# A change to a kernel

A Trainium2 kernel in raw Bass. Each change is traced through the code before it is run; then its result is given, and at the end why.

## The inputs

From the reference program:

~~~python
D_MODEL = 1024
BATCH = 1
SEQ = 512
DEPTH = 2
N_MIXERS = 2
SSM_GROUP = 16
SSM_GROUPS = D_MODEL // SSM_GROUP
SSM_STATE = 64
CONV_WIDTH = 3
FFN_HIDDEN = ((8 * D_MODEL + 3 * 256 - 1) // (3 * 256)) * 256
N_SSM_LAYERS = (DEPTH + 1) // 2
N_CONV_LAYERS = DEPTH // 2
RMS_EPS = 1e-6
DT_MIN = 1e-3
DT_MAX = 1e-1
N_ATTN_LAYERS = (DEPTH + 1) // 2
N_HGRN_LAYERS = DEPTH // 2
ATTN_HEAD_DIM = 64
ATTN_HEADS = D_MODEL // ATTN_HEAD_DIM
DILATED_PATTERNS = ((128, 1), (512, 4), (2048, 16))
N_GROUPS = len(DILATED_PATTERNS)
ROPE_THETA = 10000.0
HGRN_EXPAND = 128
HGRN_HEADS = D_MODEL // HGRN_EXPAND
HGRN_DK = HGRN_EXPAND
HGRN_DV = D_MODEL // HGRN_HEADS
HGRN_CHUNK = 64
D_FF = 4 * D_MODEL
LN_EPS = 1e-5
DEEPNORM_ALPHA = (2 * DEPTH) ** 0.25
DEEPNORM_BETA = (8 * DEPTH) ** -0.25
F32 = jnp.float32
_drawn_inputs = setup_inputs
def setup_inputs(seed=0):
    out = dict(first_inputs(seed))
    for name, value in second_inputs(seed + 1).items():
        if name != "x":
            out[name + "_2"] = value
    return out
def setup_inputs(seed=0):
    import zlib
    import numpy as np
    out = dict(_drawn_inputs(seed))
    spreads = {}
    factors = {'norm1_g': 4.498,
     'norm2_g': 6.319,
     'b_ada': 2.91,
     'ssm_a_re': 64.0,
     'ssm_a_im': 47.384,
     'ssm_log_step': 55.64,
     'ssm_b_re': 64.0,
     'ssm_b_im': 64.0,
     'ssm_c_re': 64.0,
     'ssm_c_im': 64.0,
     'final_g': 2.819,
     'hgrn_norm_g_2': 24.077,
     'lb_logits_2': 8.0}
    for name, (base, spread) in spreads.items():
        noise = np.random.default_rng([zlib.crc32(name.encode()), seed]).standard_normal(out[name].shape)
        drawn = base * np.exp(spread * noise) if base else spread * noise
        out[name] = __import__('jax').numpy.asarray(drawn.astype(out[name].dtype))
    for name, factor in factors.items():
        out[name] = (out[name] * factor).astype(out[name].dtype)
    return out
~~~

## The kernel

This version passes the check below. Parts that the changes do not touch are left out, as marked.

~~~python
import itertools
import math
from contextlib import ExitStack
import numpy as np
from concourse import mybir
from concourse.alu_op_type import AluOpType as ALU
F32 = mybir.dt.float32
F32R = mybir.dt.float32r
BF16 = mybir.dt.bfloat16
I32 = mybir.dt.int32
ACT = mybir.ActivationFunctionType
AX = mybir.AxisListType
P = 128
D = 1024
T = 512
KT = D // P
# ... lines 17 to 19 left out
DFF_CHUNKS0 = (8, 8, 6)
# ... lines 21 to 23 left out
RMS_EPS, LN_EPS = 1e-6, 1e-5
# ... lines 25 to 34 left out
P_FFN_B = P_CONVO + 2
P_ATTN = P_FFN_B + 17
# ... lines 37 to 49 left out
HB = ((6, 0), (6, 0), (6, 4), (6, 4))
# ... lines 51 to 53 left out
LAST = {1: P_FFN_A - 1, 2: P_CONV - 1, 3: P_FFN_B - 1, 4: P_ATTN - 1, 5: P_FFN_C - 1, 6: P_HGRN - 1, 7: P_FFN_D - 1, 8: N_PAIRS - 1}
LN_INDEX = {5: 0, 6: 1, 7: 2, 8: 3}
def half(h):
    return slice(h * H2, (h + 1) * H2)
def first_halved(n):
    return 6 if n == 1 else 4
# ... lines 60 to 76 stand in the diff
    if P_CONV <= p < P_CONVO:
        return (4 * 384, 4 * 384)
    if P_ATTN <= p < P_ATTNO:
# ... lines 80 to 85 left out
def build(nc, xT, xU, cT, cC, adap, adaw, bada, norms, s5a, s5bc, s5d, wstream, convw, lnp, hgn, lbl,
          rot, masks, hmask, consts, jsel, gsel, out):
    with ExitStack() as ctx:
# ... lines 89 to 91 left out
        def sb(name, shape, dt=F32, c=ctx):
            return c.enter_context(nc.sbuf_tensor(name, shape, dt))
        X = sb("X", [P, KT, T])
        cst = sb("cst", [P, 3 * P + 4])
        ident, ones_d, ones_h = cst[:, 0:P], cst[:, P:2 * P], cst[:, 2 * P:3 * P]
        MODS = sb("MODS", [P, 96])
        NRM = sb("NRM", [P, 5, KT])
        AM = sb("AM", [P, 4, KT])
        LNP = sb("LNP", [P, 8, KT])
# ... lines 101 to 107 stand in the diff
        ada_land = [sb("ada_land" + str(i), [P, HALF], c=land) for i in range(4)]
        land.close()
        over = ExitStack()
# ... lines 111 to 118 left out
        PS = ctx.enter_context(nc.psum_tensor("PS", [P, 8, 512], F32))
# ... lines 120 to 131 left out
        BC = sb("BC", [P, 4, 32, 16], c=s5)
# ... lines 133 to 166 left out
        Hh = sb("Hh", [P, KT, T], F32R)
        Hl = sb("Hl", [P, KT, T], F32R)
# ... lines 169 to 172 left out
        WhA, WlA, QKb = [], [], []
# ... lines 174 to 177 left out
        tmp = sb("tmp", [P, 4, T])
        nv = sb("nv", [P, 3, T])
        mu = sb("mu", [P, T])
        SQA = nv[:, 1, :]
        at = ExitStack()
        ROT = tmp[:, 2:4, :]
        MK = sb("MK", [P, 4, 512], BF16, c=at)
        QK = sb("QK", [P, 6, T], c=at)
        V0 = sb("V0", [P, 6, P], c=at)
        V12 = sb("V12", [P, 4, 2 * P], c=at)
        QKT = ([QKb[x // 2][:, x % 2, :] for x in range(6)], [QK[:, x, :] for x in range(6)])
        swp = (mu, Rn)
        Pr = (nv[:, 0, :], sq[:, 0, :])
# ... lines 191 to 197 stand in the diff
        HST = sb("HST", [P, 2, 3, 4], c=hg)
        RST = sb("RST", [P, T], c=hg)
        HQ, HKD, HKE, HS0, HS1 = (sb(n, [P, T], c=hg) for n in ("HQ", "HKD", "HKE", "HS0", "HS1"))
        Hq = (HQ, sq[:, 1, :])
        Hkd = (HKD, tmp[:, 1, :])
        Hke = (HKE, tmp[:, 2, :])
        Hf = (HS1, nv[:, 0, :])
# ... lines 205 to 211 left out
        SS = (sb("SS", [P, 7, P], c=hg), nv[:, 0:2, :].rearrange("p a n -> p (a n)")[:, 0:7 * P].rearrange("p (c e) -> p c e", c=7))
# ... lines 213 to 225 left out
        late_in = sem("late_in")
# ... lines 227 to 233 left out
        acc_ready = sem("acc_ready")
        free_act = sem("free_act")
        free_dve = sem("free_dve")
        out_done = sem("out_done")
        v_ord = sem("v_ord")
        a_ord = sem("a_ord")
        nm_x = sem("nm_x")
        nm_sq = sem("nm_sq")
        nm_sa = sem("nm_sa")
        nm_mm = sem("nm_mm")
        nm_xs = sem("nm_xs")
        nm_mean = sem("nm_mean")
        nm_v = sem("nm_v")
        nm_r0 = sem("nm_r0")
        nm_t = sem("nm_t")
        nm_h = sem("nm_h")
        nm_l = sem("nm_l")
        nm_xb = sem("nm_xb")
        nm_m2, nm_ctr, nm_y = sem("nm_m2"), sem("nm_ctr"), sem("nm_y")
        acc_half = sem("acc_half")
# ... lines 254 to 256 left out
            def step(self, ins):
                ins.then_inc(self.s, 1)
                self.n += 1
            def sync(self):
                self.eng.wait_ge(self.s, self.n)
            def link(self, ins):
                self.step(ins)
                self.sync()
# ... lines 265 to 272 left out
        at_s = {n: sem("at_" + n) for n in (
# ... lines 274 to 279 left out
            "v0",
            "v",
            "s",
            "max",
            "p",
            "pn",
# ... lines 286 to 292 stand in the diff
            return a[:, 256 * f:256 * f + 256].rearrange("p (r b n) -> p r b n", r=2, b=4)
        def w_part(w, wa, p, h, n):
            if P_ATTN <= p < P_ATTNO:
                return wa[p % 2][:, h * n:(h + 1) * n]
            return w[:, p % 2, h * HALF:h * HALF + n]
        def w_high(p, h, n):
            return w_part(Wh, WhA, p, h, n)
        def w_low(p, h, n):
            return w_part(Wl, WlA, p, h, n)
        def attn_bank(un, i):
            return (11 * un + i) % 4
# ... lines 304 to 331 left out
        def by_class(a):
            return a.rearrange("p (r n) -> p n r", r=4)
# ... lines 334 to 340 left out
        def class_half(a, h):
            return a.rearrange("p (r n) -> p n r", r=4)[:, 64 * h:64 * h + 64, :]
        def class_columns(a, h):
            return a.rearrange("p (r n) -> p r n", r=4)[:, :, 64 * h:64 * h + 64]
# ... lines 345 to 423 left out
        def _(pe):
            mm = nc.tensor.matmul
            def norm_sums(n, h):
                ln, b, c = LN_INDEX.get(n), norm_bank(n, h), half(h)
                pe.wait_ge(nm_x, tiles_done(n, 7, h))
                if h == 0:
                    if ln is not None:
                        pe.wait_ge(nm_xs, 2 * ln + 1)
                        mm(PS[:, b + 1, c], ones_d, nv[:, 0, c], start=True, stop=True).then_inc(nm_mean, 1)
                    pe.wait_ge(nm_sa, square_adds_done(n, 7, 0))
                    mm(PS[:, b, c], ones_d, SQA[:, c], start=True, stop=True).then_inc(nm_mm, 1)
                    return
                pe.wait_ge(nm_sa, square_adds_done(n, 6, h))
                mm(PS[:, b, c], ones_d, SQA[:, c], start=True, stop=False)
                if ln is not None:
                    pe.wait_ge(nm_xs, 2 * ln + h + 1)
                    mm(PS[:, b + 1, c], ones_d, nv[:, 0, c], start=True, stop=False)
                    mm(PS[:, b + 1, c], ones_d, X[:, KT - 1, c], start=False, stop=True).then_inc(nm_mean, 1)
                pe.wait_ge(nm_sq, squares_done(n, 7, h))
                mm(PS[:, b, c], ones_d, sq[:, 1, c], start=False, stop=True).then_inc(nm_mm, 1)
# ... lines 444 to 610 left out
            def first_product(p, nt, n, lead):
# ... lines 612 to 629 left out
                for m in range(nt):
                    for k in range(lead, KT):
                        if m == 0:
                            pe.wait_ge(nm_l, normed_done(n, k, 1))
                        last = one(k, m, half(1))
                    last.then_inc(acc_ready, 1 if m < nt - 1 else 5 - nt)
            def after_hidden(first):
                return lambda k: pe.wait_ge(hid_l, first + k + 1)
            def swiglu(p0, n, name):
                h0 = HID[name]
                p, done = p0, 0
                for ci, tiles in enumerate(DFF_CHUNKS0):
                    for j in range(tiles // 2):
                        if ci == 0 and j == 0:
                            first_product(p, 4, n, 4)
                        else:
# ... lines 646 to 652 stand in the diff
                        p += 1
                    done += tiles
            def sq_relu(p0, n, name):
                h0 = HID[name]
                for ci in range(4):
                    for j in range(4):
                        p = p0 + 4 * ci + j
# ... lines 660 to 697 left out
            def attn_free(un, i):
# ... lines 699 to 707 left out
                elif i < 9:
                    pe.wait_ge(at_s["v"], 2 * un + i - 6)
                else:
                    pe.wait_ge(at_s["v0"], 2 * un + i - 8)
            def attn_k(p, m, bank, k):
                c0 = k * 384 + m * P
                o = PS[:, bank, :]
# ... lines 715 to 727 stand in the diff
                    pe.wait_ge(split_l, 2 * p + 2)
                attn_free(un, i)
                for k in range(KT):
                    last = attn_k(p, m, attn_bank(un, i), k)
                last.then_inc(acc_ready, 2 if m == 2 and i < 6 else 1)
            def attn_values(un, i):
                p = P_ATTN + 3 * un + 2
# ... lines 735 to 812 left out
            def outputs7(r):
                if r == 0:
                    pe.wait_ge(at_s["v"], 16)
                    pe.wait_ge(at_s["v0"], 16)
                    pe.wait_ge(at_s["otl"], 7)
# ... lines 818 to 821 left out
                for x in range(2):
                    for h in range(2):
                        one(h, V12[:, r, x * P:(x + 1) * P], 2 + x, 0, P, start=x == 0)
                for w, (lo, hi) in ((0, (0, 64)), (2, (64, 96)), (1, (96, P))):
                    for hf in range(2):
                        for h in range(2):
                            last = one(h, V0[:, 2 * w + hf, :], hf, lo, hi, stop=hf == 1)
                last.then_inc(at_s["o"], 1)
# ... lines 830 to 845 stand in the diff
                    for r in range(3):
                        attn_dense(un, 2 * r)
                        attn_dense(un, 2 * r + 1)
# ... lines 849 to 1053 left out
            for i in range(2):
                mm(centred(i), ones_d, twice(nv[:, 0, c]), start=True, stop=False)
                mm(centred(i), ident, X[:, 4 + 2 * i:6 + 2 * i, c], start=False, stop=True).then_inc(nm_ctr, 1)
        @block.scalar
        def _(act):
            o = Order(act, a_ord)
            A = nc.scalar.activation
            def squares(n, ks, h=None):
                c = slice(0, T) if h is None else half(h)
                for k in ks:
                    if n:
                        act.wait_ge(nm_x, tiles_done(n, k, h))
                    if n == 0 and k >= 2:
                        act.wait_ge(nm_mm, k - 1)
                    if n and k < 2:
# ... lines 1069 to 1075 stand in the diff
                o.link(A(nv[:, 1, c], nv[:, 2, c], ACT.Ln))
                A(Rn[:, c], nv[:, 1, c], ACT.Exp, scale=-0.5).then_inc(nm_r0, 1)
            def split(p, widths):
                s = p % 2
                for h in range(2):
                    act.wait_ge(raw_in[h], 16 * (2 + p + 1))
                    if h == 0 and p >= 2:
                        act.wait_ge(acc_ready, 4 * (p - 1))
                    nc.scalar.copy(w_high(p, h, widths[h]), raw[:, h, 0:widths[h]]).then_inc(split_h, 1)
            def split_half(p, h):
                act.wait_ge(raw_in[h], 16 * (2 + p + 1))
                if h == 0:
                    act.wait_ge(acc_ready, 4 * (p - 1))
                if p == P_ATTNO:
                    act.wait_ge(at_s["s"], 28)
                w = half_width(p)[h]
                nc.scalar.copy(w_high(p, h, w), raw[:, h, 0:w]).then_inc(split_h, 1)
            SECOND = {2: P_CONV + 1, 5: P_FFN_C + 1, 7: P_FFN_D + 1}
            def ahead(p):
                if p + 1 in SECOND.values():
                    split_half(p + 1, 1)
                elif p + 1 < N_PAIRS:
                    split(p + 1, half_width(p + 1))
            def normed(n, h, ks, shift):
# ... lines 1100 to 1108 stand in the diff
                            t = centred(0)[:, k - 4, :]
                        A(X[:, k, c], t, ACT.Identity, bias=shift(k), scale=LNP[:, 6, k:k + 1]).then_inc(nm_l, 1)
                        continue
                    A(Hh[:, k, c], t, ACT.Identity, bias=shift(k)).then_inc(nm_h, 1)
                    if n in LN_INDEX:
                        A(X[:, k, c], t, ACT.Identity, bias=shift(k)).then_inc(nm_xb, 1)
            def norm(n, shift=None):
                nc.scalar.preload_act_table_set("natural_log_exp_and_others")
                squares(n, range(4))
                squares(n, range(4, KT), 0)
                if n == 2:
                    act.wait_ge(s5_s["mods"], 2)
                rsqrt_estimate(n, 0)
                normed(n, 0, (0, 1), shift)
                squares(n, (4, 5), 1)
# ... lines 1124 to 1140 stand in the diff
                if n in LN_INDEX and n < 8:
                    act.wait_ge(nm_xb, 16 * (LN_INDEX[n] + 1))
            act.wait_ge(c_in, 16)
            A(csb[:, :, :], cs[:, :].rearrange("p (k o) -> p k o", o=1).broadcast_to([P, KT, 32]), ACT.Silu).then_inc(s5_s["cact"], 1)
# ... lines 1145 to 1148 left out
            A(PS[:, 0, 0:224], PH[:, :, :].rearrange("p k i -> p (k i)"), ACT.Sin).then_inc(s5_s["prm_a"], 1)
            A(SH[:, :, :], PH[:, :, :], ACT.Sin, scale=0.5).then_inc(s5_s["prm_a"], 1)
            nc.scalar.preload_act_table_set("natural_log_exp_and_others")
            squares(0, range(2, KT))
            act.wait_ge(nm_v, 1)
# ... lines 1154 to 1289 left out
            def up_pair(p, func, g0, nt):
                ahead(p)
                for m in range(nt):
# ... lines 1293 to 1296 left out
                    A(tmp[:, t % 4, :], PS[:, 4 * (p % 2) + m, :], func).then_inc(hid_t, 1)
                hc[0] += nt
                act_free(hc[0])
                for m in range(nt):
                    t = hc[1] + m
                    act.wait_ge(hid_f, 10 + t + 1)
                    nc.scalar.copy(Gh[:, g0 + m, :], tmp[:, t % 4, :]).then_inc(hid_h, 1)
                hc[1] += nt
            def down_pair(p):
                ahead(p)
                act.sem_inc(free_act, 1)
            def swiglu(p0):
                p = p0
                for tiles in DFF_CHUNKS0:
                    for j in range(tiles // 2):
# ... lines 1312 to 1319 stand in the diff
                p = P_CONV + j
                t = hc[1]
                ahead(p)
                act.wait_ge(acc_ready, 4 * p + 2)
                act.wait_ge(hid_l, t)
                A(tmp[:, 2, :], PS[:, 4 * (p % 2) + 1, :], ACT.Identity).then_inc(hid_t, 1)
# ... lines 1326 to 1328 left out
                nc.scalar.copy(Gh[:, j, :], tmp[:, 3, :]).then_inc(hid_h, 1)
                hc[1] += 1
                if j == 3:
                    act.wait_ge(lb_diff, 1)
                    o.link(A(LB[:, 3, :], LB[:, 2, :], ACT.Sigmoid, scale=-1.0))
                    A(LB[:, 2, :], LB[:, 2, :], ACT.Sigmoid).then_inc(lb_done, 1)
            for j in range(2):
# ... lines 1336 to 1345 stand in the diff
                    ins = nc.scalar.copy(swp[i % 2][32 * a:32 * a + 32, :], PS[32 * (a ^ 1):32 * (a ^ 1) + 32, attn_bank(un, i), :])
                ins.then_inc(at_s["swap"], 1)
            def attn_exp(un, r):
                for h in range(2):
                    act.wait_ge(at_s["max"], 8 * un + 2 * r + h + 1)
                    j = 2 * (r % 2) + h
                    A(Pr[h][:, :], Pr[h][:, :], ACT.Exp, bias=sm[:, 0, j:j + 1], scale=-1.0, accum_out=sm[:, 1, j:j + 1]).then_inc(at_s["p"], 1)
            def attn_pt(un, r):
                for h in range(2):
                    act.wait_ge(at_s["pt"], 8 * un + 2 * r + h + 1)
                    if un == 7:
                        act.wait_ge(at_s["o"], 7 + r)
                        nc.scalar.copy(PT7[h], PS[:, 4 + h, :]).then_inc(at_s["ptc"], 1)
# ... lines 1359 to 1361 left out
                    for part, c in ((PT0, 0), (PTX, 256)):
                        ins = nc.scalar.copy(part[h][:, :, r * P:(r + 1) * P], PS[:, 6 + h, c:c + 256].rearrange("p (x n) -> p x n", x=2))
                    ins.then_inc(at_s["ptc"], 1)
            def attn_v0t(un):
                act.wait_ge(acc_ready, 4 * (P_ATTN + 3 * un + 2) + 1)
                if un:
                    act.wait_ge(at_s["v0x"], 2 * un)
                for f in range(2):
                    nc.scalar.copy(by_block(V0T, f), by_class2(PS[:, attn_bank(un, 6), :], f)).then_inc(at_s["v0t"], 1)
            def attn_v12(un, i):
# ... lines 1372 to 1382 stand in the diff
                    if i == 0:
                        if un:
                            attn_v12(un - 1, 8)
                            attn_v0(un - 1)
                            act.sem_inc(free_act, 3)
                    elif i < 7:
# ... lines 1389 to 1507 left out
        def _(dve):
            o = Order(dve, v_ord)
            V_ = nc.vector
            TT, TS, STT = V_.tensor_tensor, V_.tensor_scalar, V_.scalar_tensor_tensor
# ... lines 1512 to 1518 left out
            def low_half(p, h):
                dve.wait_ge(split_h, 2 * p + h + 1)
                w = half_width(p)[h]
                TT(w_low(p, h, w), raw[:, h, 0:w], w_high(p, h, w).bitcast(F32), ALU.subtract).then_inc(split_l, 1)
            def ahead(p):
                if p + 1 < N_PAIRS:
                    low(p + 1, half_width(p + 1))
            def newton(r, v, a, b):
                link(TT(a, r, r, ALU.mult))
                link(STT(b, a, -0.5, v, ALU.mult, ALU.mult))
                link(STT(r, b, 1.5, r, ALU.add, ALU.mult))
# ... lines 1530 to 1698 left out
            sums, bias = PS[:, 4, 0:16].rearrange("p (j a) -> p j a", j=4), bada_s[:, 0:16].rearrange("p (a j) -> p j a", a=4)
# ... lines 1700 to 1725 left out
            def ada2(a):
# ... lines 1727 to 1732 left out
                for m in range(2):
                    w = (adah[:, a % 3, :] if a < ADA2_END[3] else adab[:, a % 2, :])[:, m * D:(m + 1) * D]
                    x = 2 * ADA2[a] + m
                    ins = STT(w, w, 1.0, (c_act1 if a < ADA2_END[3] else c_act2)[:, :], ALU.mult, ALU.mult, accum_out=MODS[:, x:x + 1])
# ... lines 1737 to 1790 left out
            NORM = {
# ... lines 1792 to 1800 left out
            def rstd(n, h, early=False):
                gain, bias, eps = NORM[n]
                ln, b, c = LN_INDEX.get(n), norm_bank(n, h), half(h)
                if ln is not None:
                    dve.wait_ge(nm_mean, 2 * ln + h + 1)
                    link(V_.tensor_copy(mu[:, c], PS[:, b + 1, c]))
                    link(STT(nv[:, 0, c], mu[:, c], -1.0, mu[:, c], ALU.mult, ALU.mult))
                    dve.wait_ge(nm_mm, 8 + halves_done(n, h))
                    STT(nv[:, 2, c], PS[:, b, c], eps, nv[:, 0, c], ALU.add, ALU.add).then_inc(nm_v, 1)
                    if n == 8:
                        for k in (0, 2):
                            step(TT(tmp[:, k:k + 2, c], X[:, k:k + 2, c], twice(mu[:, c]), ALU.subtract))
                    else:
                        for k in range(AHEAD):
                            step(TT(tmp[:, k % 4, c], X[:, k, c], mu[:, c], ALU.subtract))
                else:
                    dve.wait_ge(nm_mm, 8 + halves_done(n, h))
                    TS(nv[:, 2, c], PS[:, b, c], eps, None, ALU.add).then_inc(nm_v, 1)
                if not early:
                    rstd_end(n, h)
            def rstd_end(n, h):
                c = half(h)
                dve.wait_ge(nm_r0, 1 + halves_done(n, h))
                newton(Rn[:, c], nv[:, 2, c], nv[:, 0, c], nv[:, 1, c])
            def scaled(n, k, h):
                gain, bias, eps = NORM[n]
                c = half(h)
                t = tmp[:, k % 4, c]
                if n in LN_INDEX:
# ... lines 1830 to 1837 stand in the diff
                c = half(0)
                t = tmp[:, k % 4:k % 4 + 2, c]
                if k >= 4:
                    dve.wait_ge(nm_l, normed_done(8, k - 3, 0))
                    link(TT(t, X[:, k:k + 2, c], twice(mu[:, c]), ALU.subtract))
                TT(t, t, twice(Rn[:, c]), ALU.mult).then_inc(nm_t, 2)
            def last_half():
                b, c = norm_bank(8, 1), half(1)
                dve.wait_ge(nm_mm, 8 + halves_done(8, 1))
                dve.wait_ge(nm_m2, 1)
                STT(nv[:, 2, c], PS[:, b, c], LN_EPS, mu[:, c], ALU.add, ALU.subtract).then_inc(nm_v, 1)
                for k in (0, 2):
                    step(TT(tmp[:, k:k + 2, c], X[:, k:k + 2, c], twice(PS[:, b + 1, c]), ALU.add))
                dve.wait_ge(nm_r0, 1 + halves_done(8, 1))
                newton(Rn[:, c], nv[:, 2, c], mu[:, c], nv[:, 1, c])
                for k in (0, 2):
                    TT(tmp[:, k:k + 2, c], tmp[:, k:k + 2, c], twice(Rn[:, c]), ALU.mult).then_inc(nm_t, 2)
                for i in range(2):
                    dve.wait_ge(nm_ctr, i + 1)
                    ins = TT(centred(i), centred(i), twice(Rn[:, c]), ALU.mult)
                    if i == 0:
                        ins.then_inc(nm_t, 2)
                    else:
                        link(ins)
                for k in (6, 7):
                    TS(X[:, k, c], centred(1)[:, k - 6, :], LNP[:, 6, k:k + 1], LNP[:, 7, k:k + 1], ALU.mult, ALU.add).then_inc(nm_y, 1)
            def lowp(n, k, h):
                gain, bias, eps = NORM[n]
# ... lines 1866 to 1875 stand in the diff
                        if k % 2 == 0:
                            last_pair(k)
                        continue
                    if k == 0:
                        scaled(n, 0, h)
                    if k + 1 < KT:
                        scaled(n, k + 1, h)
                    lowp(n, k, h)
# ... lines 1884 to 1894 left out
            dve.wait_ge(nm_x, tiles_done(1, 7, 1))
            dve.sem_inc(free_dve, 1)
# ... lines 1897 to 1899 left out
            def last_down(p, n, add):
                ln = LN_INDEX.get(n)
                def tiles(k, h):
# ... lines 1903 to 1906 left out
                    if k == 4 and h == 0:
                        for x in range(1, 4):
                            add_square(n, x)
# ... lines 1910 to 1916 stand in the diff
                            dve.wait_ge(nm_x, tiles_done(n, x, h))
                            sync()
                            ins = TT(nv[:, 0, c], nv[:, 0, c], X[:, x, c], ALU.add)
                            if n == 8 and h == 1 and x == KT - 2:
                                link(ins)
                                STT(nv[:, 0, c], nv[:, 0, c], -1.0, X[:, KT - 1, c], ALU.mult, ALU.subtract).then_inc(nm_xs, 1)
                            elif x < KT - 1 - h:
                                step(ins)
                            else:
                                ins.then_inc(nm_xs, 1)
# ... lines 1927 to 1934 left out
                tiles(4, 0)
                tiles(6, 0)
                rstd(n, 0)
                normed(n, 0, (0, 1))
                tiles(4, 1)
                normed(n, 0, (2, 3))
# ... lines 1941 to 1962 stand in the diff
                TT(Gl[:, g, :], tmp[:, t % 4, :], Gh[:, g, :].bitcast(F32), ALU.subtract).then_inc(hid_l, 1)
            def up_swiglu(p, g0):
                ahead(p)
                for m in range(2):
                    t = hc[1] + m
                    dve.wait_ge(hid_t, hc[0] + m + 1)
                    dve.wait_ge(acc_ready, 4 * p + 3 + m)
                    TT(tmp[:, t % 4, :], PS[:, 4 * (p % 2) + 2 + m, :], tmp[:, t % 4, :], ALU.mult).then_inc(hid_f, 1)
                dve.wait_ge(hid_f, 10 + hc[1] + 2)
                dve.sem_inc(free_dve, 1)
# ... lines 1973 to 1976 left out
            def down(p, m0, add, final=None, ln=False, fetch=True):
                if fetch:
                    ahead(p)
                for m in range(4):
                    dve.wait_ge(acc_ready, 4 * p + m + 1)
                    ins = add(m0 + m, PS[:, 4 * (p % 2) + m, :], slice(0, T))
# ... lines 1983 to 1993 left out
                else:
                    dve.wait_ge(nm_x, tiles_done(final, m0 + 3, 0))
                dve.sem_inc(free_dve, 1)
            def gated(g2):
                return lambda k, ps, c: STT(X[:, k, c], ps, MODS[:, g2 + k:g2 + k + 1], X[:, k, c], ALU.mult, ALU.add)
            def swiglu(p0, g2, n):
                p = p0
                for tiles in DFF_CHUNKS0:
                    for j in range(tiles // 2):
# ... lines 2003 to 2005 left out
                            ada2(12 + 2 * (p - P_FFN_A) + 1)
                        if p == P_FFN_A + 1:
                            dve.wait_ge(ada2_used, 16)
# ... lines 2009 to 2014 stand in the diff
                                dve.wait_ge(ada2_used, len(ADA2))
                                link(TT(MODS[:, 48:96], MODS[:, 48:96], bada2[:, 32:80], ALU.add))
                                for i, c0 in ((2, 56), (3, 80)):
                                    link(STT(AM[:, i, :], MODS[:, c0:c0 + 8], 1.0, NRM[:, i, :], ALU.add, ALU.mult))
                                dve.sem_inc(s5_s["mods"], 1)
                            last_down(p, n, gated2(g2))
# ... lines 2021 to 2027 left out
                def add(k, ps, c):
                    for m in range(2):
                        STT(X[:, k + m, c], ps[:, m, :], MODS[:, g2 + k + m:g2 + k + m + 1], X[:, k + m, c], ALU.mult, ALU.add).then_inc(nm_x, 1)
# ... lines 2031 to 2040 left out
                def add(k, ps, c):
                    x = X[:, k:k + 2, c]
                    if n_xb:
                        dve.wait_ge(nm_xb, n_xb)
                    if first:
                        STT(x, x, ALPHA, ps, ALU.mult, ALU.add).then_inc(nm_x, 2)
                    else:
                        TT(x, x, ps, ALU.add).then_inc(nm_x, 2)
# ... lines 2049 to 2072 left out
            for j in range(8):
# ... lines 2074 to 2078 left out
                dve.wait_ge(acc_ready, 4 * p + 4)
# ... lines 2080 to 2083 left out
                TT(tmp[:, 3, :], tmp[:, 3, :], PS[:, 4 * s, :], ALU.mult).then_inc(hid_f, 1)
                dve.wait_ge(hid_f, 10 + t + 1)
                dve.sem_inc(free_dve, 1)
                dve.wait_ge(hid_h, t + 1)
                TT(Gl[:, j, :], tmp[:, 3, :], Gh[:, j, :].bitcast(F32), ALU.subtract).then_inc(hid_l, 1)
                hc[0] += 1
                hc[1] += 1
# ... lines 2091 to 2097 stand in the diff
                if i == 0 and un >= 2:
                    dve.wait_ge(at_s["s"], 4 * (un - 1))
                TT(tmp[:, 0, :], PS[:, attn_bank(un, i), :], ROT[:, 0, :], ALU.mult).then_inc(at_s["qf"], 1)
                TT(tmp[:, 1, :], swp[i % 2][:, :], ROT[:, 1, :], ALU.mult).then_inc(at_s["swf"], 1)
                dve.wait_ge(at_s["qf"], n)
                dve.wait_ge(at_s["swf"], n)
                if i == 1:
                    for f in range(2):
                        ins = TT(by_block(QKT[un % 2][1], f), by_class2(tmp[:, 0, :], f), by_class2(tmp[:, 1, :], f), ALU.add)
                        if f == 0:
                            step(ins)
                    ins.then_inc(at_s["qk"], 1)
                    sync()
                else:
                    TT(QKT[un % 2][i], tmp[:, 0, :], tmp[:, 1, :], ALU.add).then_inc(at_s["qk"], 1)
# ... lines 2113 to 2124 left out
            def attn_out(un, lo=0, hi=4, bank=6):
                dve.wait_ge(at_s["o"], un + 1 if un < 7 else 7 + hi)
# ... lines 2127 to 2129 left out
                ins = TT(Gl[:, un, :].rearrange("p (n r) -> p r n", r=4)[:, lo:hi, :], src, high.bitcast(F32), ALU.subtract)
                if hi == 4:
                    ins.then_inc(at_s["otl"], 1)
                else:
                    link(ins)
            for un in range(8):
                p = P_ATTN + 3 * un
                for i in range(9):
                    if un and i % 2 == 0 and i < 8:
# ... lines 2139 to 2144 stand in the diff
                        attn_out(un - 1)
                    if i % 3 < 2 and (un or i > 1):
                        low_half(p + i // 3 + 1, i % 3)
                dve.sem_inc(free_dve, 3 if un < 7 else 2)
# ... lines 2149 to 2155 left out
            dve.wait_ge(at_s["otl"], 8)
            dve.sem_inc(free_dve, 1)
# ... lines 2158 to 2195 left out
            def hg_states(un, h):
# ... lines 2197 to 2199 left out
                for c in range(1, 7):
                    ins = STT(SS[h][:, c, :], SS[h][:, c - 1, :], Heb[h][:, 64 * c + 63:64 * c + 64], PS[:, HB[un][h] + c % 2, (c // 2) * P:(c // 2) * P + P],
# ... lines 2202 to 2263 left out
        def _(pool):
            g_ = nc.gpsimd
            n = [0]
            def link(ins):
                ins.then_inc(pord, 1)
                n[0] += 1
                pool.wait_ge(pord, n[0])
            pord = sem("pool_ord")
            TTg = g_.tensor_tensor
            def step(ins):
                ins.then_inc(pord, 1)
                n[0] += 1
# ... lines 2276 to 2327 left out
            def s5_e(t):
# ... lines 2329 to 2333 left out
                cr, ci = BC[:, 2], BC[:, 3]
# ... lines 2335 to 2379 left out
def layout(x, c, norm1_g, norm2_g, w_ada, b_ada, ssm_a_re, ssm_a_im, ssm_log_step, ssm_b_re, ssm_b_im, ssm_c_re, ssm_c_im,
# ... lines 2381 to 2412 left out
    def add(w):
        k = w.shape[0] // P
        n = w.shape[1]
        w = np.ascontiguousarray(w).reshape(k, P, n).transpose(1, 0, 2)
        blk = np.zeros((P, 2, HALF), f)
        blk[:, 0, :4 * n] = w[:, 0:4].reshape(P, -1)
        blk[:, 1, :(k - 4) * n] = w[:, 4:].reshape(P, -1)
        pairs.append(blk.reshape(P, 2 * HALF))
# ... lines 2421 to 2425 left out
        for tiles in DFF_CHUNKS0:
# ... lines 2427 to 2440 left out
    for un in range(8):
# ... lines 2442 to 2447 left out
        for ci in range(4):
# ... lines 2449 to 2456 left out
    for un in range(1, 3):
# ... lines 2458 to 2478 left out
    n0 = np.array(KEY0)[i // 32]
# ... lines 2480 to 2520 left out
~~~

## The check

Each version is built for the chip and then run in the instruction-level simulator with its race detector on. The run must end, and the outputs must be finite and agree with the reference within bounds. A version can fail by a data race, a semaphore race, a deadlock, NaN or inf, wrong values, a read of memory that it has not written, or a refusal by the build. The simulator fills memory that was never written with NaN and refuses most reads of bytes that still belong to an earlier tile. The race detector takes semaphore waits and drains, with what follows from them, as order. Queue order serves between TensorE's matmuls and transposes, except in the row-tile case below; on another engine it does not order a compute instruction's write after an earlier compute instruction's read, whatever the distance. It also counts as data races, when nothing orders them, two engines on one PSUM bank and 32-partition quadrant, reads included; two matmuls from different row tiles of one tiling mode into one bank and quadrant; and two Pool instructions in which different Q7 cores both read or both write the same 16 partitions, the cores being counted from each operand's start partition. A wait on an engine's compute instruction covers its earlier compute instructions. Most reads of SBUF or PSUM bytes last written under another tensor's name are refused, padding included.

## Change 1, to the kernel above

~~~diff
--- before.py
+++ after.py
@@ -60,17 +60,25 @@
 def tiles_done(n, k, h):
     f = first_halved(n)
     before = 0 if n == 1 else 10 + 12 * (n - 2)
+    if n == 4 and k >= f:
+        return before + f + 2 * (k - f + 1)
     return before + (k + 1 if k < f else f + h * (KT - f) + k - f + 1)
 def squares_done(n, k, h):
     return 8 + tiles_done(n, k, h)
 def square_adds_done(n, k, h):
     f = first_halved(n)
     before = 0 if n == 1 else 8 + 10 * (n - 2)
+    if n == 4:
+        return before + (k if k < KT - 1 else 10)
     return before + (k if k < f else f - 1 + h * (KT - f) + k - f + 1)
 def halves_done(n, h):
     return 2 * (n - 1) + h + 1
 def normed_done(n, k, h):
+    if n == 4:
+        return 16 * (n - 1) + 2 * (k + 1)
     return 16 * (n - 1) + 8 * h + k + 1
+def half_tiles_before(n):
+    return 2 * (n - 1 if n < 5 else n - 2)
 def norm_bank(n, h):
     return 4 * ((LAST[n] + 1 + h) % 2)
 def half_width(p):
@@ -101,7 +109,7 @@
         CW = sb("CW", [P, 3, KT])
         HG = sb("HG", [P, KT])
         LB = sb("LB", [P, 4, KT])
-        spare = sb("spare", [P, KT])
+        sm = sb("sm", [P, 2, 4])
         sq = sb("sq", [P, 2, T])
         Rn = sb("Rn", [P, T])
         land = ExitStack()
@@ -191,7 +199,7 @@
         PTX = (QKb[3][:, :, :], nv[:, 1:3, :])
         PT7 = (nv[:, 1, :], nv[:, 2, :])
         V0T = sq[:, 1, :]
-        sm = sb("sm", [P, 2, 4], c=at)
+        RK = sb("RK", [P, 10], c=at)
         at.close()
         hg = ExitStack()
         HM = sb("HM", [P, 64], c=hg)
@@ -286,7 +294,8 @@
             "pt",
             "ptc",
             "o",
-            "otl")}
+            "otl",
+            "rk")}
         def by_block(a, f):
             return a[:, 256 * f:256 * f + 256].rearrange("p (b r n) -> p r b n", b=4, r=2)
         def by_class2(a, f):
@@ -646,7 +655,7 @@
                             product(p, p % 2, KT, 4, Hh, Hl)
                         p += 1
                     for d in range(2):
-                        if d == 1 and ci == 2:
+                        if d == 1 and ci == 2 and n == 1:
                             last_product(p, n + 1, tiles)
                         else:
                             product(p, p % 2, tiles, 4, Gh, Gl, by_k=d == 0, ready=after_hidden(h0 + done) if d == 0 else None)
@@ -715,13 +724,16 @@
                 mm(o, WhA[p % 2][:, c0:c0 + P], Hl[:, k, :], start=k == 0, stop=False)
                 mm(o, WlA[p % 2][:, c0:c0 + P], Hh[:, k, :], start=False, stop=False)
                 return mm(o, WhA[p % 2][:, c0:c0 + P], Hh[:, k, :], start=False, stop=k == KT - 1)
-            def attn_k_half(m, k, h):
-                c0 = k * 384 + m * P
-                o = class_columns(PS[:, m, :], h)
-                hh, hl = class_columns(Hh[:, k, :], h), class_columns(Hl[:, k, :], h)
-                mm(o, WhA[P_ATTN % 2][:, c0:c0 + P], hl, start=k == 0, stop=False)
-                mm(o, WlA[P_ATTN % 2][:, c0:c0 + P], hh, start=False, stop=False)
-                return mm(o, WhA[P_ATTN % 2][:, c0:c0 + P], hh, start=False, stop=k == KT - 1)
+            def attn_square_sums():
+                pe.wait_ge(nm_sa, square_adds_done(4, KT - 1, 0))
+                mm(PS[:, 4, :], ones_d, SQA, start=True, stop=True)
+                for r in range(4):
+                    mm(PS[:, 5, r:r + 1], SQA.rearrange("p (n r) -> p r n", r=4)[:, r, :], ones_d[:, 0:1], start=True, stop=True)
+                for w, n0 in enumerate((0, 64, 32)):
+                    for f in range(2):
+                        j, c0 = 4 + 2 * w + f, 256 * f + 2 * n0
+                        last = mm(PS[:, 5, j:j + 1], nv[:, 0, c0:c0 + P], ones_d[:, 0:1], start=True, stop=True)
+                last.then_inc(nm_mm, 2)
             def attn_tile(un, i):
                 p, m = P_ATTN + 3 * un + i // 3, i % 3
                 if m == 0:
@@ -830,16 +842,12 @@
             for un in range(8):
                 if un == 0:
                     wait_pair(P_ATTN)
-                    for h in range(2):
-                        for k in range(KT):
-                            if h == 0 and k == 4:
-                                norm_sums(4, 1)
-                            pe.wait_ge(nm_l, normed_done(4, k, h))
-                            for m in range(3):
-                                last = attn_k_half(m, k, h)
-                                if h == 1 and k == KT - 1:
-                                    last.then_inc(acc_ready, 2 if m == 2 else 1)
-                    for i in range(3, 9):
+                    for k in range(KT):
+                        pe.wait_ge(nm_l, normed_done(4, k, 0))
+                        last = attn_k(P_ATTN, 0, attn_bank(0, 0), k)
+                    last.then_inc(acc_ready, 1)
+                    attn_square_sums()
+                    for i in range(1, 9):
                         attn_dense(0, i)
                 else:
                     scores(un - 1, 0)
@@ -1069,7 +1077,7 @@
                         act.wait_ge(nm_mm, 8 + 2 * (n - 1))
                     if n and k >= 3:
                         act.wait_ge(nm_sa, square_adds_done(n, k - 2, h))
-                    A(SQA if n and k == 0 else sq[:, k % 2, c], X[:, k, c], ACT.Square).then_inc(nm_sq, 1)
+                    A(SQA if n and k == 0 else sq[:, k % 2, c], X[:, k, c], ACT.Square).then_inc(nm_sq, 2 if n == 4 and k >= 4 else 1)
             def rsqrt_estimate(n, h):
                 c = half(h)
                 act.wait_ge(nm_v, 1 + halves_done(n, h))
@@ -1100,9 +1108,6 @@
                 c = half(h)
                 for k in ks:
                     act.wait_ge(nm_t, normed_done(n, k, h))
-                    if shift is None:
-                        nc.scalar.copy(class_half(Hh[:, k, :], h), X[:, k, c].rearrange("p (n r) -> p n r", r=4)).then_inc(nm_h, 1)
-                        continue
                     t = tmp[:, k % 4, c]
                     if n == 8:
                         if h and k >= 4:
@@ -1124,17 +1129,11 @@
                 normed(n, 0, (2, 3), shift)
                 squares(n, (6, 7), 1)
                 normed(n, 0, (4, 5), shift)
-                if n == 4:
-                    split_half(P_ATTN + 1, 0)
-                    rsqrt_estimate(n, 1)
-                    normed(n, 0, (6, 7), shift)
-                    split_half(P_ATTN + 1, 1)
-                else:
-                    normed(n, 0, (6, 7), shift)
-                    if n == 8:
-                        act.wait_ge(nm_mean, 2 * LN_INDEX[8] + 2)
-                        A(mu[:, half(1)], PS[:, norm_bank(8, 1) + 1, half(1)], ACT.Square).then_inc(nm_m2, 1)
-                    rsqrt_estimate(n, 1)
+                normed(n, 0, (6, 7), shift)
+                if n == 8:
+                    act.wait_ge(nm_mean, 2 * LN_INDEX[8] + 2)
+                    A(mu[:, half(1)], PS[:, norm_bank(8, 1) + 1, half(1)], ACT.Square).then_inc(nm_m2, 1)
+                rsqrt_estimate(n, 1)
                 if n in SECOND:
                     split_half(SECOND[n], 0)
                 normed(n, 1, range(KT - 2 if n == 8 else KT), shift)
@@ -1312,8 +1311,30 @@
                         up_pair(p, ACT.Silu, 2 * j, 2)
                         p += 1
                     for _ in range(2):
-                        down_pair(p)
+                        if p < P_ATTN - 2:
+                            down_pair(p)
                         p += 1
+            def scaled_input():
+                def tile(k):
+                    act.wait_ge(nm_x, tiles_done(4, k, 0))
+                    A(by_class(Hh[:, k, :]), X[:, k, :].rearrange("p (n r) -> p n r", r=4), ACT.Copy, scale=NRM[:, 4, k:k + 1]).then_inc(nm_h, 2)
+                    squares(4, (k,))
+                ahead(P_ATTN - 2)
+                act.sem_inc(free_act, 1)
+                nc.scalar.preload_act_table_set("natural_log_exp_and_others")
+                for k in range(4):
+                    tile(k)
+                down_pair(P_ATTN - 1)
+                for k in range(4, KT):
+                    tile(k)
+                split_half(P_ATTN + 1, 0)
+                act.wait_ge(nm_v, 1 + halves_done(4, 0))
+                o.link(A(nv[:, 1, :], nv[:, 2, :], ACT.Ln))
+                A(Rn[:, :], nv[:, 1, :], ACT.Exp, scale=-0.5).then_inc(nm_r0, 1)
+                act.wait_ge(nm_v, 1 + halves_done(4, 1))
+                o.link(A(sq[:, 0, 16:26], sq[:, 0, 0:10], ACT.Ln))
+                A(RK[:, :], sq[:, 0, 16:26], ACT.Exp, scale=-0.5).then_inc(nm_r0, 1)
+                split_half(P_ATTN + 1, 1)
             swiglu(P_FFN_A)
             norm(2, lambda k: MODS[:, 48 + k:49 + k])
             for j in range(8):
@@ -1336,10 +1357,12 @@
                 down_pair(P_CONVO + j)
             norm(3, lambda k: MODS[:, 72 + k:73 + k])
             swiglu(P_FFN_B)
-            norm(4)
+            scaled_input()
             def attn_swap(un, i):
                 n = 6 * un + i
                 act.wait_ge(acc_ready, 4 * (P_ATTN + 3 * un + i // 3) + i % 3 + 1)
+                if n == 1:
+                    act.wait_ge(at_s["rk"], 1)
                 if n >= 2:
                     act.wait_ge(at_s["swf"], n - 1)
                 for a in range(4):
@@ -1372,11 +1395,16 @@
                 act.wait_ge(acc_ready, 4 * (P_ATTN + 3 * un + 2) + i - 4)
                 if un:
                     act.wait_ge(at_s["o"], un)
-                nc.scalar.copy(V12[:, 2 * i - 14:2 * i - 12, :].rearrange("p r e -> p (r e)"), PS[:, attn_bank(un, i), :]).then_inc(at_s["v"], 1)
+                for x in range(2):
+                    r = 2 * i - 14 + x
+                    ins = A(V12[:, r, :], PS[:, attn_bank(un, i), 256 * x:256 * x + 256], ACT.Copy, scale=RK[:, r:r + 1])
+                ins.then_inc(at_s["v"], 1)
             def attn_v0(un):
                 for i, lo, hi in ((9, 0, 4), (10, 4, 6)):
                     act.wait_ge(at_s["v0x"], 2 * un + i - 8)
-                    nc.scalar.copy(V0[:, lo:hi, :].rearrange("p j e -> p (j e)"), PS[:, attn_bank(un, i), 0:(hi - lo) * P]).then_inc(at_s["v0"], 1)
+                    for j in range(lo, hi):
+                        ins = A(V0[:, j, :], PS[:, attn_bank(un, i), (j - lo) * P:(j - lo) * P + P], ACT.Copy, scale=RK[:, 4 + j:5 + j])
+                    ins.then_inc(at_s["v0"], 1)
             for un in range(8):
                 p = P_ATTN + 3 * un
                 for i in range(9):
@@ -1830,8 +1858,6 @@
                     if k >= AHEAD:
                         link(TT(t, X[:, k, c], mu[:, c], ALU.subtract))
                     STT(t, t, gain(k), Rn[:, c], ALU.mult, ALU.mult).then_inc(nm_t, 1)
-                elif bias is None:
-                    STT(X[:, k, c], X[:, k, c], gain(k), Rn[:, c], ALU.mult, ALU.mult).then_inc(nm_t, 1)
                 else:
                     STT(t, X[:, k, c], gain(k), Rn[:, c], ALU.mult, ALU.mult).then_inc(nm_t, 1)
             def last_pair(k):
@@ -1866,10 +1892,7 @@
                 c = half(h)
                 hh = Hh[:, k, :].bitcast(F32)
                 dve.wait_ge(nm_h, normed_done(n, k, h))
-                if bias is None:
-                    TT(class_half(Hl[:, k, :], h), X[:, k, c].rearrange("p (n r) -> p n r", r=4), class_half(hh, h), ALU.subtract).then_inc(nm_l, 1)
-                else:
-                    STT(Hl[:, k, c], tmp[:, k % 4, c], bias(k), hh[:, c], ALU.add, ALU.subtract).then_inc(nm_l, 1)
+                STT(Hl[:, k, c], tmp[:, k % 4, c], bias(k), hh[:, c], ALU.add, ALU.subtract).then_inc(nm_l, 1)
             def normed(n, h, ks):
                 for k in ks:
                     if n == 8:
@@ -1910,7 +1933,7 @@
                     if h:
                         dve.wait_ge(acc_ready, 4 * p + k - 2)
                     else:
-                        dve.wait_ge(acc_half, 2 * (n - 1) + k // 2 - 1)
+                        dve.wait_ge(acc_half, half_tiles_before(n) + k // 2 - 1)
                     add(k, PS[:, 4 * (p % 2) + 2 * h + k // 2 - 2, :].rearrange("p (m n) -> p m n", m=2), c)
                     if ln is not None:
                         for x in (k, k + 1) if k == 4 or h == 0 else (k,):
@@ -1941,22 +1964,62 @@
                 tiles(6, 1)
                 dve.wait_ge(nm_x, tiles_done(n, 7, 1))
                 dve.sem_inc(free_dve, 1)
-                if n == 4:
-                    normed(n, 0, (4, 5))
-                    rstd(n, 1, early=True)
-                    normed(n, 0, (6, 7))
-                    low_half(P_ATTN + 1, 0)
-                    rstd_end(n, 1)
-                else:
-                    normed(n, 0, range(4, KT))
-                    if n == 8:
-                        last_half()
-                        return
-                    rstd(n, 1)
-                normed(n, 1, range(4))
-                if n == 4:
-                    low_half(P_ATTN + 1, 1)
-                normed(n, 1, range(4, KT))
+                normed(n, 0, range(4, KT))
+                if n == 8:
+                    last_half()
+                    return
+                rstd(n, 1)
+                normed(n, 1, range(KT))
+            def scaled_input(add):
+                def tile(k):
+                    hh = Hh[:, k, :].bitcast(F32)
+                    dve.wait_ge(nm_h, normed_done(4, k, 0))
+                    STT(by_class(Hl[:, k, :]), X[:, k, :].rearrange("p (n r) -> p n r", r=4), NRM[:, 4, k:k + 1], by_class(hh),
+                        ALU.mult, ALU.subtract).then_inc(nm_l, 2)
+                    if k:
+                        dve.wait_ge(nm_sq, squares_done(4, k, 0))
+                        if k > 1:
+                            dve.wait_ge(nm_sa, square_adds_done(4, k - 1, 0))
+                        TT(SQA, SQA, sq[:, k % 2, :], ALU.add).then_inc(nm_sa, 1)
+                p = P_ATTN - 2
+                ahead(p)
+                for k in range(4):
+                    dve.wait_ge(acc_ready, 4 * p + k + 1)
+                    add(k, PS[:, 4 * (p % 2) + k, :], slice(0, T)).then_inc(nm_x, 1)
+                dve.wait_ge(nm_x, tiles_done(4, 3, 0))
+                dve.sem_inc(free_dve, 1)
+                for k in range(4):
+                    tile(k)
+                p = P_ATTN - 1
+                ahead(p)
+                for k in range(4, KT):
+                    dve.wait_ge(acc_ready, 4 * p + k - 3)
+                    add(k, PS[:, 4 * (p % 2) + k - 4, :], slice(0, T)).then_inc(nm_x, 2)
+                    if k == KT - 1:
+                        dve.wait_ge(nm_x, tiles_done(4, k, 0))
+                        dve.sem_inc(free_dve, 1)
+                    tile(k)
+                dve.wait_ge(nm_sa, square_adds_done(4, KT - 1, 0) - 3)
+                for f in range(2):
+                    ins = V_.tensor_copy(by_block(nv[:, 0, :], f), SQA.rearrange("p (b n f r) -> p f r b n", b=4, n=32, f=2, r=2)[:, f])
+                    ins.then_inc(nm_sa, 1 + f)
+                dve.wait_ge(nm_mm, 8 + halves_done(4, 1))
+                TS(nv[:, 2, :], PS[:, 4, :], RMS_EPS, None, ALU.add).then_inc(nm_v, 1)
+                TS(sq[:, 0, 0:10], PS[:, 5, 0:10], RMS_EPS, None, ALU.add).then_inc(nm_v, 1)
+                low_half(P_ATTN + 1, 0)
+                dve.wait_ge(nm_r0, 1 + halves_done(4, 0))
+                link(TT(nv[:, 0, :], Rn[:, :], Rn[:, :], ALU.mult))
+                link(STT(nv[:, 0, :], nv[:, 0, :], -0.5, nv[:, 2, :], ALU.mult, ALU.mult))
+                link(STT(PS[:, 6, :], nv[:, 0, :], 1.5, Rn[:, :], ALU.add, ALU.mult))
+                dve.wait_ge(late_in, 16 * 6)
+                for x in range(2):
+                    step(TT(by_class(ROT[:, x, :]), by_class(ROT[:, x, :]), PS[:, 6, :].rearrange("p (n r) -> p n r", r=4), ALU.mult))
+                dve.wait_ge(nm_r0, 1 + halves_done(4, 1))
+                newton(RK[:, :], sq[:, 0, 0:10], sq[:, 0, 16:26], sq[:, 0, 16:26])
+                dve.sem_inc(at_s["rk"], 1)
+                low_half(P_ATTN + 1, 1)
+            def normed_input(k):
+                STT(X[:, k, :], X[:, k, :], NRM[:, 4, k:k + 1], PS[:, 6, :], ALU.mult, ALU.mult).then_inc(nm_t, 2)
             hc = [10, 0]
             def hidden_out(t, g):
                 dve.wait_ge(hid_h, t + 1)
@@ -2009,6 +2072,9 @@
                             dve.wait_ge(c2_in, 16)
                             link(TT(MODS[:, 40:48], MODS[:, 40:48], bada2[:, 24:32], ALU.add))
                         p += 1
+                    if n == 4 and tiles == DFF_CHUNKS0[2]:
+                        scaled_input(gated(g2))
+                        continue
                     for d in range(2):
                         if tiles == DFF_CHUNKS0[2] and d == 1:
                             if n == 2:
@@ -2091,7 +2157,6 @@
             down(P_CONVO, 0, gated(64), 3)
             last_down(P_CONVO + 1, 3, gated2(64))
             swiglu(P_FFN_B, 88, 4)
-            dve.wait_ge(late_in, 16 * 6)
             def attn_rot(un, i):
                 n = 6 * un + i + 1
                 dve.wait_ge(at_s["swap"], n)
@@ -2139,6 +2204,9 @@
                         attn_max(un - 1, i // 2)
                     if 1 <= i < 7:
                         attn_rot(un, i - 1)
+                    if un == 0 and 3 <= i < 7:
+                        normed_input(2 * i - 6)
+                        normed_input(2 * i - 5)
                     if un and i % 2 == 0 and i < 8:
                         attn_weights(un - 1, i // 2)
                     if un and i == 8:
~~~

### Trace

1. Hunks in order.
 - Counting helpers get an n=4 case, and `half_tiles_before` skips norm 4.
 - `spare` becomes `sm`; `RK` [P, 10] takes the old place of `sm` in `at`.
 - New semaphore `rk`.
 - On PE, `last_product` is kept only for n == 1; `attn_k_half` gives way to `attn_square_sums` (banks 4 and 5), and unit 0 becomes dense tiles.
 - On ACT, squares of n=4 step `nm_sq` by 2 for k>=4; `scaled_input` replaces `norm(4)`; V copies scale by `RK`; the swap n==1 waits on `rk`.
 - On DVE, the `bias is None` arms go; `scaled_input` and `normed_input` come; the `late_in` wait moves.

2. Do the counters of norm 4 still meet the old totals?
 - `nm_x` starts at 10 + 24 = 34. Four adds of 1 and four of 2 give 46. `tiles_done(4,4)` = 34+4+2 = 40 and `tiles_done(4,7)` = 46. Norm 5 starts at 46.
 - `nm_sq` follows it, with 1 for k<4 and 2 after.
 - `nm_sa` starts at 28. Adds k=1..7 give 35; the copies' `1 + f` give 36 and 38. The PE waits for 38 and DVE waits for 38-3 = 35. Norm 5 starts at 38.
 - `nm_h` and `nm_l` start at 48 and rise by 2 to 64, which equals 16*4.
 - `nm_t` gets eight times 2 from `normed_input`.
 - `nm_mm` goes from 14 to 16, `nm_v` to 8 and 9, and `nm_r0` to 8 and 9.

 All agree. The argument h=None reaches only branches that do not use h.

3. Does `acc_half` stay matched? The PE calls `last_product` in `swiglu` only for n == 1, so norm 4 adds none. `half_tiles_before(5)` = 6 is the total of norms 1 to 3. `acc_ready` for pair P_ATTN-1 comes from `product`; DVE waits for 4p+1 to 4p+4. For P_ATTN the first tile gives 1, tile 1 gives 1 and tile 2 gives 2, which is four.

4. Can the new order deadlock? DVE `ahead(P_ATTN-2)` and four adds run first, then tiles 0 to 3. ACT does `ahead(P_ATTN-2)`, then tiles 0 to 3 against `nm_x` 35 to 38. At k=3 ACT waits for `nm_sa` 29, the DVE add of k=1, which needs only `nm_sq` of k=1. Pair P_ATTN-1 was split by `ahead(P_ATTN-2)`; `down_pair(P_ATTN-1)` splits P_ATTN and waits for 4*(P_ATTN-1), already met.

 The PE enters tile 0 on `nm_l`, then waits for `nm_sa` 38. DVE reaches its copies without any further PE result. DVE's `low_half(P_ATTN+1, 0)` needs ACT's `split_half(P_ATTN+1, 0)`, which ACT issues before waiting for `nm_v`. No cycle is seen. The late DMA's own trigger is left out, so `late_in` cannot be traced to its start; its count of 96 is unchanged.

5. Is the tile work ordered on memory? ACT writes Hh[k] after `nm_x`, which follows DVE's wait on the down product; the PE finished the up products before that. DVE's Hl write waits on `nm_h`. For k=4 DVE does not wait on its own X add, but ACT's `nm_h` follows the `nm_x` of that add, so the order passes through ACT. Square 0 lands in SQA; the first add waits for the square of k=1, a later ACT instruction. Square k reuses sq[k%2] only after add k-2. This closes by those waits.

6. What of PSUM? The removed code put the halves of unit 0 in banks 0 to 2 beside a norm sum chosen by `norm_bank(4, 1)`, which fits an even P_ATTN; P_ATTN-1 then holds banks 4 to 7. `attn_square_sums` overwrites 4 and 5 after `nm_sa` 38, later than every DVE add from those banks. Each matmul there has start and stop, so the cleared written-bits lose no sum: the Trainium skill's PSUM page says only bits are cleared, not data. DVE reads after `nm_mm` 16. The PE moves on to banks 0 to 3 by `(11 * un + i) % 4`, so no bank is shared.

7. Bank 6 holds the reciprocal root while `normed_input` reads it, the last time at i = 6 of unit 0. When is it overwritten? The transposed weights use `PS[:, 6 + h`. They need `p`, which needs `max` from unit 1's DVE work, issued after all `normed_input`; a wait on it covers the earlier DVE instructions. The scores' own banks are left out; `PT7` using 4+h beside 6+h suggests 4 and 5. Nothing printed puts scores in bank 6.

8. Are the 10 token columns right? RK column r is the sum over SQA "(n r)", token 4n+r, as V12 row r needs. For the other six, the copy puts token 128b+4n+2f+r at 256f+64b+32r+n. The class layout 2f+r, 32b+n under `by_class2` and `by_block` lands at the same place. Windows start at 2*n0 = 0, 128, 64 for w = 0, 1, 2. `outputs7` uses w=2 for queries 64 to 95 and w=1 for 96 to 127, which agrees with n0 = 32 and 64. V0 slot is 2w+f and its scale is RK[4+j]. The copied destination and source have three free dims each, equal shapes 2, 4, 32.

9. Are the scalings whole? Hh plus Hl is X times `NRM[:, 4]`. Q and K pass the rotation with both tables multiplied by the root, viewed through `by_class` from token order. V is scaled by RK per partition. The residual becomes X times gain times root. Every factor occurs once. The root itself gets one Newton step in both forms; in `newton(RK, ...)`, a and b share sq[:, 0, 16:26], and each step is linked, so in-place use is sound.

10. Scratch hazards. nv[:, 1] is overwritten by ACT's Ln after `nm_v` 8, which follows the PE's reads. DVE writes sq[:, 0, 0:10] after `nm_mm` 16, which covers its own read of square 6. ACT's Exp fills RK before Newton reads it. Swap 1 overwrites Rn, and its `rk` wait covers DVE's reads; the same wait comes before every V copy that reads RK. Swap 0 writes `mu`, unused by norm 4. ROT's in-place steps are followed by Newton's synced links before `attn_rot`.

11. X in `normed_input` is overwritten after ACT's reads (`nm_sq`, `nm_h`) and DVE's own reads, which the PE's `nm_sa` wait and DVE's `nm_mm` wait cover.

12. Operand legality. Copy with a [P, 1] scale pointer is an ACTIVATE with scale, which the ScalarE page allows. Matmuls with one output column and stride-4 stationary operands are fp32. Each DVE operation has at most one PSUM input: `normed_input` reads X and bank 6; the bank 6 write is 4-byte. RK is 8 bytes larger than the `sm` it replaces, and `sm` stands where the equal-sized `spare` stood.

13. Weighing: counters, order, column maps and factors all close. The riskiest access is bank 6 kept live into unit 0; the order by `max` closes it for the transposes, with scores and the late DMA trigger unseen. The forecast is that the version will pass, with a bank 6 race or a hang on `late_in` as the remaining risks.

Verdict before the run: it passes the check (chance of passing: 77 in 100).

### Result

The version passed the check. It also gave the right result on a Trainium2 chip.

## Why change 1 passed

A near version failed with a data race:

~~~text
RaceCondition: Single-core race (core 0)
WRITE(Rn) without proper synchronization with prior op READ(Rn) which is DVE instruction #811, but this WRITE is only synchronized with DVE instructions through #807.
Prior Instruction I-20531 : DVE TensorScalarPtr wait:S[v_ord]>=338 out=[dt.float32@PS_set+3072:[[4096, 128], [1, 512]]] in=[dt.float32@nv_set:[[1536, 128], [1, 512]], 1.5, dt.float32@Rn_set:[[512, 128], [1, 512]]] op0=AluOpType.add reverse0=False op1=AluOpType.mult reverse1=False apply_transpose=False is_tensor_scalar_addr=False is_scalar_tensor_tensor=True is_tensor_tensor_scan=False negate_second_output=False  update:S[v_ord]++1
[cut]
~~~

From that version to this one:

~~~diff
--- before.py
+++ after.py
@@ -1362,4 +1362,6 @@
                 n = 6 * un + i
                 act.wait_ge(acc_ready, 4 * (P_ATTN + 3 * un + i // 3) + i % 3 + 1)
+                if n == 1:
+                    act.wait_ge(at_s["rk"], 1)
                 if n >= 2:
                     act.wait_ge(at_s["swf"], n - 1)
@@ -1394,6 +1396,4 @@
                 if un:
                     act.wait_ge(at_s["o"], un)
-                if un == 0:
-                    act.wait_ge(at_s["rk"], 1)
                 for x in range(2):
                     r = 2 * i - 14 + x
~~~

The easiest place to break is `Rn`. In the new `scaled_input`, DVE reads all of `Rn` in `link(TT(nv[:, 0, :], Rn[:, :], Rn[:, :], ALU.mult))` and again in the STT that writes `PS[:, 6, :]`. Soon afterwards ACT overwrites `Rn`, because `swp = (mu, Rn)` and `attn_swap` copies into `swp[i % 2]`: swap 0 goes to `mu`, swap 1 to `Rn`. For n == 1 the older waits give no order against those reads: `acc_ready` counts PE tiles, and the `swf` wait starts at `if n >= 2:`.

The line that closes it is `act.wait_ge(at_s["rk"], 1)` under `if n == 1:`. DVE issues `dve.sem_inc(at_s["rk"], 1)` after the linked `newton(RK, ...)`, hence after the waits that cover both reads of `Rn`.

The near version had that wait only in the V12 copy of unit 0, which ACT issues after swap 1. Its message shows the result: the WRITE of `Rn` is synchronised with DVE only through #807, while the read is #811, the TensorScalarPtr with 1.5 and `Rn` as inputs and PSUM offset 3072 (512 fp32 columns times 6) as output. The message as shown does not print the writer; the repair only moves the wait ahead of swap 1 and the race is gone, so the writer is the swap 1 copy. Moving the wait earlier on ACT also still covers the later reads of `RK`.

The trace in hindsight. The forecast was right. Step 10 decided it: "Swap 1 overwrites Rn, and its `rk` wait covers DVE's reads", which is the pair the near version's message shows. Step 13 ranked bank 6 as the riskiest access instead, so the weighing missed the place that had actually failed.

Step 5 is too broad in "Square k reuses sq[k%2] only after add k-2": for k = 2 no add 0 exists, since square 0 goes to SQA and sq[:, 0] has no earlier square of this norm. The add rule holds from k = 3.

The counts of step 2 recount correctly. Steps 4 and 7 rested on left-out lines (the late DMA's start, the scores' banks); the pass settles both for the simulator. The chip run shows a right result there, not race freedom.

To carry over. When a change makes one engine read a buffer that another engine later reuses as scratch, as `Rn` is in `swp`, find the first overwrite and check that a wait ahead of it, not one issued later on that engine, covers the last new read.
